# Memory K/V projections run as 512-column two-head jobs, with the last HGRN head's `mul` products all on VectorE

A Trainium2 kernel in Tile, reviewed for correctness before it was run.

## The reference

~~~python
import math
import jax, jax.numpy as jnp
from jax import lax
import numpy as np
D_MODEL = 1024
BATCH = 1
SEQ = 512
DEPTH = 1
DEC_BATCH = 1
DEC_SEQ = 64
PAST_LEN = 256
CHUNK = 64
N_MEM = 256
EPS = 1e-6
HG_HEADS = 8
HG_KD = 128
HG_VD = 128
HG_WIDTH = HG_HEADS * HG_VD
GLA_BLOCK = 16
DF_HEADS = 8
DF_HD = 64
DF_VD = 2 * DF_HD
DF_WIDTH = DF_HEADS * DF_VD
Q_BLOCK = 128
MEM_HEADS = 4
MEM_HD = 256
MEM_WIDTH = MEM_HEADS * MEM_HD
N_BRANCH = 3
BR_WIDTH = HG_WIDTH
COL_SIZES = (HG_HEADS * HG_KD, HG_HEADS * HG_KD, HG_WIDTH, HG_WIDTH,
             DF_HEADS * 2 * DF_HD, DF_HEADS * 2 * DF_HD, DF_WIDTH, DF_WIDTH,
             MEM_WIDTH, MEM_WIDTH, N_BRANCH * D_MODEL)
IN_COLS = sum(COL_SIZES)
kernel_name = 'hgrn2_diffattn_gated_streaming_encoder_step'
def rms_norm(x, g):
    xf = x.astype(jnp.float32)
    y = xf * lax.rsqrt(jnp.mean(xf * xf, axis=-1, keepdims=True) + EPS)
    return (y * g.astype(jnp.float32)).astype(x.dtype)
def split_columns(a):
    bounds = tuple(int(b) for b in np.cumsum(COL_SIZES)[:-1])
    return jnp.split(a, bounds, axis=-1)
def hgrn2_recurrence(q, k, v, logf, s0):
    B, H, T, _ = q.shape
    pad = (-T) % GLA_BLOCK
    if pad:
        pw = ((0, 0), (0, 0), (0, pad), (0, 0))
        q, k, v, logf = (jnp.pad(a, pw) for a in (q, k, v, logf))
    nb = (T + pad) // GLA_BLOCK
    def to_blocks(a):
        return jnp.moveaxis(a.reshape(B, H, nb, GLA_BLOCK, a.shape[-1]), 2, 0)
    causal = jnp.tril(jnp.ones((GLA_BLOCK, GLA_BLOCK), dtype=bool))
    def step(s, blk):
        qb, kb, vb, gb = blk
        b = jnp.cumsum(gb, axis=2)
        b_end = b[:, :, -1:, :]
        q_dec = qb * jnp.exp(b)
        k_inv = kb * jnp.exp(-b)
        att = jnp.where(causal, jnp.einsum('bhtk,bhsk->bhts', q_dec, k_inv), 0.0)
        o = jnp.einsum('bhts,bhsv->bhtv', att, vb) + jnp.einsum('bhtk,bhkv->bhtv', q_dec, s)
        s = (jnp.exp(b_end[:, :, 0, :])[..., None] * s
             + jnp.einsum('bhsk,bhsv->bhkv', kb * jnp.exp(b_end - b), vb))
        return s, o
    s_T, o = lax.scan(step, s0, tuple(to_blocks(a) for a in (q, k, v, logf)))
    o = jnp.moveaxis(o, 0, 2).reshape(B, H, nb * GLA_BLOCK, -1)[:, :, :T]
    return o, s_T
def diff_softmax_pair(q, k, v, lam, mask):
    s = jnp.einsum('bqhcd,bshcd->bhcqs', q, k).astype(jnp.float32) * (DF_HD ** -0.5)
    if mask is not None:
        s = jnp.where(mask, s, -jnp.inf)
    p = jax.nn.softmax(s, axis=-1)
    a = p[:, :, 0] - lam * p[:, :, 1]
    return jnp.einsum('bhqs,bshv->bqhv', a.astype(v.dtype), v)
def diff_attention_prompt(q, k, v, lam):
    B, T = q.shape[:2]
    nqb = T // Q_BLOCK
    q_blocks = jnp.moveaxis(q.reshape(B, nqb, Q_BLOCK, DF_HEADS, 2, DF_HD), 1, 0)
    k_chunk = jnp.arange(T) // CHUNK
    def one_block(args):
        qi, i = args
        q_chunk = (i * Q_BLOCK + jnp.arange(Q_BLOCK)) // CHUNK
        mask = k_chunk[None, :] <= q_chunk[:, None]
        return diff_softmax_pair(qi, k, v, lam, mask)
    o = lax.map(one_block, (q_blocks, jnp.arange(nqb)))
    return jnp.moveaxis(o, 0, 1).reshape(B, T, DF_HEADS, DF_VD)
def memory_kv(mem, g_mem, w_mkv, g_mk):
    B, N, _ = mem.shape
    k, v = jnp.split(rms_norm(mem, g_mem) @ w_mkv, 2, axis=-1)
    k = rms_norm(k.reshape(B, N, MEM_HEADS, MEM_HD), g_mk)
    return k, v.reshape(B, N, MEM_HEADS, MEM_HD)
def memory_attention(q, k, v):
    s = jnp.einsum('bthd,bnhd->bhtn', q, k).astype(jnp.float32) * (MEM_HD ** -0.5)
    p = jax.nn.softmax(s, axis=-1)
    return jnp.einsum('bhtn,bnhd->bthd', p.astype(v.dtype), v)
def encoder_layer(x, s0, past_k, past_v, mem_k, mem_v, lb, lam_init,
                  g_norm, w_in, g_hg_out, g_dq, g_dk, lam_q1, lam_k1, lam_q2, lam_k2,
                  g_dsub, g_mq, w_branch, w_out):
    B, T, _ = x.shape
    f32 = jnp.float32
    xn = rms_norm(x, g_norm)
    hq, hf, hi, za, dq, dk, dv, zb, mq, zm, gr = split_columns(xn @ w_in)
    hf = hf.astype(f32)
    logf = jnp.log(lb + (1.0 - lb) * jax.nn.sigmoid(hf))
    hk = (1.0 - lb) * jax.nn.sigmoid(-hf)
    def heads(a):
        return a.astype(f32).reshape(B, T, HG_HEADS, -1).transpose(0, 2, 1, 3)
    o_hg, s_new = hgrn2_recurrence(heads(hq), heads(hk), heads(hi), heads(logf), s0.astype(f32))
    y_a = rms_norm(o_hg.transpose(0, 2, 1, 3), g_hg_out).reshape(B, T, HG_WIDTH).astype(x.dtype)
    q = rms_norm(dq.reshape(B, T, DF_HEADS, 2, DF_HD), g_dq)
    k = rms_norm(dk.reshape(B, T, DF_HEADS, 2, DF_HD), g_dk)
    v = dv.reshape(B, T, DF_HEADS, DF_VD)
    lam = (jnp.exp(jnp.sum(lam_q1.astype(f32) * lam_k1.astype(f32)))
           - jnp.exp(jnp.sum(lam_q2.astype(f32) * lam_k2.astype(f32))) + lam_init)
    if past_k is None:
        o_df = diff_attention_prompt(q, k, v, lam)
    else:
        k_all = jnp.concatenate([past_k.astype(k.dtype), k], axis=1)
        v_all = jnp.concatenate([past_v.astype(v.dtype), v], axis=1)
        o_df = diff_softmax_pair(q, k_all, v_all, lam, None)
    y_b = (rms_norm(o_df, g_dsub) * (1.0 - lam_init)).reshape(B, T, DF_WIDTH)
    q_m = rms_norm(mq.reshape(B, T, MEM_HEADS, MEM_HD), g_mq)
    y_m = memory_attention(q_m, mem_k.astype(x.dtype), mem_v.astype(x.dtype)).reshape(B, T, MEM_WIDTH)
    gates = jax.nn.sigmoid(gr.astype(f32)).astype(x.dtype).reshape(B, T, N_BRANCH, D_MODEL)
    h = 0
    for n, (y_n, z_n) in enumerate(((y_a, za), (y_b, zb), (y_m, zm))):
        h = h + gates[:, :, n] * ((y_n * jax.nn.silu(z_n)) @ w_branch[n])
    y = x + h @ w_out
    return y, s_new, k, v
def setup_inputs(seed: int = 0) -> dict:
    key = jax.random.key(seed)
    ks = jax.random.split(key, 26)
    def nrm(k, shape, scale=1.0):
        return scale * jax.random.normal(k, shape, jnp.float32)
    def gain(k, shape):
        return 1.0 + 0.02 * jax.random.normal(k, shape, jnp.float32)
    return {
        'x_prompt': nrm(ks[0], (BATCH, SEQ, D_MODEL)),
        'x_sample': nrm(ks[1], (DEC_BATCH, DEC_SEQ, D_MODEL)),
        'mem_prompt': nrm(ks[2], (BATCH, N_MEM, D_MODEL)),
        'cache_diff_k': nrm(ks[3], (DEPTH, DEC_BATCH, PAST_LEN, DF_HEADS, 2, DF_HD)),
        'cache_diff_v': nrm(ks[4], (DEPTH, DEC_BATCH, PAST_LEN, DF_HEADS, DF_VD)),
        'cache_mem_k': nrm(ks[5], (DEPTH, DEC_BATCH, N_MEM, MEM_HEADS, MEM_HD)),
        'cache_mem_v': nrm(ks[6], (DEPTH, DEC_BATCH, N_MEM, MEM_HEADS, MEM_HD)),
        'state_hgrn': nrm(ks[7], (DEPTH, DEC_BATCH, HG_HEADS, HG_KD, HG_VD), 0.3),
        'g_norm': gain(ks[8], (DEPTH, D_MODEL)),
        'w_in': nrm(ks[9], (DEPTH, D_MODEL, IN_COLS), D_MODEL ** -0.5),
        'hg_lb_logits': nrm(ks[10], (DEPTH + 1, HG_HEADS * HG_KD), 0.1),
        'g_hg_out': gain(ks[11], (DEPTH, HG_VD)),
        'g_dq': gain(ks[12], (DEPTH, DF_HD)),
        'g_dk': gain(ks[13], (DEPTH, DF_HD)),
        'lam_q1': nrm(ks[14], (DEPTH, DF_HD), 0.1),
        'lam_k1': nrm(ks[15], (DEPTH, DF_HD), 0.1),
        'lam_q2': nrm(ks[16], (DEPTH, DF_HD), 0.1),
        'lam_k2': nrm(ks[17], (DEPTH, DF_HD), 0.1),
        'g_dsub': gain(ks[18], (DEPTH, DF_VD)),
        'g_mem': gain(ks[19], (DEPTH, D_MODEL)),
        'w_mkv': nrm(ks[20], (DEPTH, D_MODEL, 2 * MEM_WIDTH), D_MODEL ** -0.5),
        'g_mq': gain(ks[21], (DEPTH, MEM_HD)),
        'g_mk': gain(ks[22], (DEPTH, MEM_HD)),
        'w_branch': nrm(ks[23], (DEPTH, N_BRANCH, BR_WIDTH, D_MODEL), BR_WIDTH ** -0.5),
        'w_out': nrm(ks[24], (DEPTH, D_MODEL, D_MODEL), D_MODEL ** -0.5),
    }
def reference(x_prompt, x_sample, mem_prompt, cache_diff_k, cache_diff_v, cache_mem_k, cache_mem_v,
              state_hgrn, g_norm, w_in, hg_lb_logits, g_hg_out, g_dq, g_dk, lam_q1, lam_k1,
              lam_q2, lam_k2, g_dsub, g_mem, w_mkv, g_mq, g_mk, w_branch, w_out):
    lower_bounds = jnp.cumsum(jax.nn.softmax(hg_lb_logits.astype(jnp.float32), axis=0), axis=0)
    s0_prompt = jnp.zeros((x_prompt.shape[0], HG_HEADS, HG_KD, HG_VD), jnp.float32)
    h_p, h_s = x_prompt, x_sample
    st_p, st_s, dk_p, dv_p, dk_s, dv_s, mk_p, mv_p = ([] for _ in range(8))
    for l in range(DEPTH):
        lam_init = 0.8 - 0.6 * math.exp(-0.3 * l)
        shared = (lower_bounds[l], lam_init, g_norm[l], w_in[l], g_hg_out[l], g_dq[l], g_dk[l],
                  lam_q1[l], lam_k1[l], lam_q2[l], lam_k2[l], g_dsub[l], g_mq[l], w_branch[l], w_out[l])
        mem_k, mem_v = memory_kv(mem_prompt, g_mem[l], w_mkv[l], g_mk[l])
        h_p, s_p, k_p, v_p = encoder_layer(h_p, s0_prompt, None, None, mem_k, mem_v, *shared)
        h_s, s_s, k_s, v_s = encoder_layer(h_s, state_hgrn[l], cache_diff_k[l], cache_diff_v[l],
                                           cache_mem_k[l], cache_mem_v[l], *shared)
        st_p.append(s_p)
        st_s.append(s_s)
        dk_p.append(k_p)
        dv_p.append(v_p)
        dk_s.append(k_s)
        dv_s.append(v_s)
        mk_p.append(mem_k)
        mv_p.append(mem_v)
    return (h_p, h_s, jnp.stack(st_p), jnp.stack(st_s), jnp.stack(dk_p), jnp.stack(dv_p),
            jnp.stack(dk_s), jnp.stack(dv_s), jnp.stack(mk_p), jnp.stack(mv_p))
_first_inputs = setup_inputs
def setup_inputs(seed=0):
    import zlib
    import numpy as np
    out = dict(_first_inputs(seed))
    spreads = {}
    factors = {'g_norm': 2.71,
     'g_hg_out': 8.0,
     'g_dq': 8.0,
     'g_dk': 2.804,
     'lam_q1': 8.0,
     'g_dsub': 8.0,
     'g_mem': 2.819,
     'g_mq': 8.0,
     'g_mk': 3.151}
    for name, (base, spread) in spreads.items():
        noise = np.random.default_rng([zlib.crc32(name.encode()), seed]).standard_normal(out[name].shape)
        drawn = base * np.exp(spread * noise) if base else spread * noise
        out[name] = __import__('jax').numpy.asarray(drawn.astype(out[name].dtype))
    for name, factor in factors.items():
        out[name] = (out[name] * factor).astype(out[name].dtype)
    return out
_narrow_inputs = setup_inputs
def setup_inputs(seed=0):
    out = dict(_narrow_inputs(seed))
    wider = {'cache_diff_k': 12.0,
     'cache_diff_v': 12.0,
     'g_hg_out': 3.87,
     'lam_q1': 3.23,
     'g_dsub': 5.48}
    for name, times in wider.items():
        mean = out[name].mean()
        out[name] = (mean + times * (out[name] - mean)).astype(out[name].dtype)
    return out
_drawn_inputs = setup_inputs
def setup_inputs(seed=0):
    import zlib
    import numpy as np
    out = dict(_drawn_inputs(seed))
    spreads = {}
    factors = {'lam_q1': 49.88}
    for name, (base, spread) in spreads.items():
        noise = np.random.default_rng([zlib.crc32(name.encode()), seed]).standard_normal(out[name].shape)
        drawn = base * np.exp(spread * noise) if base else spread * noise
        out[name] = __import__('jax').numpy.asarray(drawn.astype(out[name].dtype))
    for name, factor in factors.items():
        out[name] = (out[name] * factor).astype(out[name].dtype)
    return out
~~~

## The kernel before

This version passed the check below.

Parts that the change does not touch are left out, as marked.

~~~python
from collections import deque
from contextlib import ExitStack
import numpy as np
import concourse.bacc as bacc
import concourse.bass as bass
import concourse.tile as tile
from concourse import mybir
from concourse._compat import with_exitstack
from concourse.bass_utils import run_bass_kernel_spmd
from concourse.masks import make_identity
F32 = mybir.dt.float32
F32R = mybir.dt.float32r
I32 = mybir.dt.int32
AF = mybir.ActivationFunctionType
ALU = mybir.AluOpType
AX = mybir.AxisListType.X
PSUM = bass.MemoryType.PSUM
P = 128
D = 1024
NK = D // P
T = 512
TS = 64
TT = T + TS
TH = TT // 2
NT = T // P
SLOT = TT + 2
EPS = 1e-6
LAM_INIT = 0.2
NEG = -1e30
KP = 640
KB = 160
K64, Q64 = 256, 512
CW = 256
NRAW = 3
NUNIT = 8
HQ, HF, HI, ZA, DQ, DK, DV, ZB, MQ, ZM, GR = [1024 * i for i in range(11)]
class Slots:
# ... lines 38 to 43 left out
    def get(self, dt=F32):
        i = self.free.popleft()
        self.n += 1
        t = self.pools[i].tile([P, SLOT], dt, tag=f"slot{i}", name=f"slot{i}_{self.n}")
# ... lines 48 to 52 left out
def encoder_step(ctx, tc, ins, outs):
    nc = tc.nc
    ve, se, ge, pe, sy = nc.vector, nc.scalar, nc.gpsimd, nc.tensor, nc.sync
    I = ins
    (y_p, y_s, st_p, st_s, dk_p, dv_p, dk_s, dv_s, mk_p, mv_p) = outs
    def pool(name, bufs, **kw):
        return ctx.enter_context(tc.tile_pool(name=name, bufs=bufs, **kw))
# ... lines 60 to 69 left out
    abanks = deque(psx.tile([P, 512], F32, name=f"abank{i}") for i in range(5))
# ... lines 71 to 80 left out
    def dbank():
        return psd.tile([P, 512], F32, tag="d", name=nm("d"))
    def small(w, tag, parts=P, bufs=2, dt=F32, pool=None):
        return (pool or sm).tile([parts, w], dt, tag=tag, name=nm(tag), bufs=bufs)
    srows = {}
    HS0, HS1 = slice(0, TS), slice(TS, P)
    def sample_rows(key, w=CW, n=2, rows=HS0):
        ts = srows.setdefault(key, [])
        if len(ts) < n:
            ts.append((cst if rows is HS0 else hpool).tile([P, w], F32, name=nm("pad" + key)))
# ... lines 91 to 94 left out
    ident = cst.tile([P, P], F32, name="ident")
    make_identity(nc, ident)
    nhalf = cst.tile([P, 24], F32, name="nhalf")
    ge.memset(nhalf, -0.5)
    xh = xp.tile([P, NK, TT], F32R, name="xh")
    xl = xp.tile([P, NK, TT], F32R, name="xl")
    xs2 = xp.tile([P, NK, 2 * TS], F32R, name="xs2")
    NBASE = 32
    NMORE = 15
# ... lines 104 to 116 left out
    class Job:
        def __init__(self, src, c0, kind, evac, name, pre=None, lhs=None):
            self.src, self.c0, self.kind, self.evac, self.name, self.pre, self.lhs = src, c0, kind, evac, name, pre, lhs
            self.raw, self.gate, self.last, self.up, self.dst, self.n = [], None, False, False, None, None
    class Unit:
        def __init__(self, width):
            tile = lambda tag: whls.tile([P, 512], F32R, tag=tag, name=nm(tag)).rearrange("p (k c) -> p k c", c=width)
# ... lines 124 to 126 left out
    LO_GE = 16
# ... lines 128 to 135 left out
    def load_next(limit):
# ... lines 137 to 142 left out
        r = raws.tile([P, 4 * CW], F32, tag="raw", name=nm("raw")).rearrange("p (k c) -> p k c", c=w)
# ... lines 144 to 146 left out
        return True
    def conv_next(limit, now=False):
        if not ops or ops[0][0] >= limit or len(jobs[ops[0][0]].raw) <= ops[0][1]:
            return False
# ... lines 151 to 154 left out
    def plan(i, j):
# ... lines 156 to 158 left out
        def read(kh):
            halves[base + kh][2] -= 1
        def split(src, width, kh, now, eng=None, wait=0, free=None):
            u = Unit(width)
            units.append(u)
# ... lines 164 to 197 left out
        else:
# ... lines 199 to 206 left out
            def op_t2(now):
                t1 = add("t1", part(0, 0), part(0, 1), ve)
                t2 = add("t2", sums["t1"], part(1, 1), ve)
                sums["slots"] = t1, t2, add("t3", part(0, 1), part(1, 1), ve)
                for kh in (0, 1, 0, 1):
                    read(kh)
                split(sums["t2"], P, None, now, ve, 1)
            def op_t1(now):
                t4 = add("t4", sums["t2"], part(1, 0), ve)
                slot2 = sums["slots"][1]
                later(2, lambda: slots.put(slot2))
# ... lines 218 to 227 left out
    def mms(j):
# ... lines 229 to 234 left out
        def done():
            for u in j.units:
                u.done = True
        if j.kind == "S":
            yield from strassen(j, unit)
        elif j.kind == "T":
            hi, lo = j.lhs()
            def group(blk, half, ps, k0, k1):
                sl = slice(half * TH, (half + 1) * TH)
# ... lines 244 to 252 left out
                if k1 == NK:
                    u.done = half == 1
                    later(1, lambda: j.evac(blk, half, ps[:, 0:TH]))
                yield
            groups = [(blk, half) for blk in range(2) for half in range(2)]
# ... lines 258 to 271 left out
        elif j.kind == "W":
            hi, lo, st, ntok = j.lhs()
            def tiles(ts, last):
                pss = [dbank() for _ in ts]
                c = 0
                for k in range(NK):
                    u = unit(k)
                    for t, ps in zip(ts, pss):
                        if t == "s":
                            todo = [(st[:, k, :], u.hi), (st[:, k, :], u.lo)]
                        else:
                            sl = slice(t * P, (t + 1) * P)
                            todo = [(hi(k)[:, sl], u.hi), (hi(k)[:, sl], u.lo), (lo(k)[:, sl], u.hi)]
                        for n, (x, w) in enumerate(todo):
                            pe.matmul(out=ps, lhsT=x, rhs=w[:, 0, :], start=(k == 0 and n == 0), stop=(k == NK - 1 and n == len(todo) - 1))
                            c += 1
                            if c % 6 == 0 and k < NK - 1:
                                yield
                    u.done = last
                for t, ps in zip(ts, pss):
                    if t == "s":
                        other = slots.get()
                        later(1, lambda ps=ps: se.activation(out=other[HS0, 0:512], in_=ps[HS1], func=AF.Copy))
                        later(2, lambda ps=ps: (j.evac("s", ps[HS0], other[HS0, 0:512]), slots.put(other)))
                    else:
                        later(1, lambda t=t, ps=ps: j.evac(t, ps))
                yield
            yield from tiles([0, 1], False)
            yield from tiles([2, "s"] if j.last else [2], False)
            yield from tiles([3] if j.last else [3, "s"], True)
            done()
        else:
            hi, lo, st, ntok = j.lhs()
            def prompt(t2):
                ps = dbank()
                for t in range(2):
                    sl = slice((2 * t2 + t) * P, (2 * t2 + t + 1) * P)
                    n = 0
                    for k in range(NK):
                        u = unit(k // 2)
                        for x, w in ((hi, u.hi), (hi, u.lo), (lo, u.hi)):
                            pe.matmul(out=ps[:, t * CW : (t + 1) * CW], lhsT=x(k)[:, sl], rhs=w[:, k % 2, :], start=(n == 0), stop=(n == 23))
                            n += 1
                            if n == 12 or (n == 24 and t == 0):
                                yield
                later(1, lambda: j.evac(t2, ps))
                yield
            def sample():
                ps = dbank()
                n = 0
                for k in range(NK):
                    u = unit(k // 2)
                    for w in (u.hi, u.lo):
                        pe.matmul(out=ps[:, 0:CW], lhsT=st[:, k, :], rhs=w[:, k % 2, :], start=(n == 0), stop=(n == 15))
                        n += 1
                other = small(CW, "lower", P)
                to, of = (HS1, HS0) if j.up else (HS0, HS1)
                later(1, lambda: se.activation(out=other[to], in_=ps[of, 0:CW], func=AF.Copy))
                later(2, lambda: j.evac("s", ps[to, 0:CW], other[to]))
                yield
            if st is not None and j.last:
                yield from sample()
            for t2 in range(ntok // 2):
                yield from prompt(t2)
            if st is not None and not j.last:
                yield from sample()
            done()
    XS = []
# ... lines 340 to 347 left out
    def build_XS():
        X = XS[0]
# ... lines 350 to 352 left out
        for k2 in range(2):
# ... lines 354 to 371 left out
            tt(ve, s4, s4, l12)
            for n, x in enumerate((s1, s2, s3, s4)):
                hi, lo = (X[:, hl, n, 2 * k2 : 2 * k2 + 2, :] for hl in range(2))
                se.activation(out=hi, in_=x, func=AF.Copy)
# ... lines 376 to 383 left out
    def strassen(j, unit):
        if not cmb:
            cmb.extend(slots.get() for _ in range(3))
        a, b, c = [cmb[i][:, odd[0] * TH : (odd[0] + 1) * TH] for i in range(3)]
        odd[0] ^= 1
# ... lines 389 to 391 left out
        def neg(blk, half, place, in0, in1):
            to = out(blk, half, place)
            ve.scalar_tensor_tensor(out=to, in0=in0, scalar=-1.0, in1=in1, op0=ALU.mult, op1=ALU.subtract)
            later(1, lambda: j.evac(blk, half, to))
        def pos(blk, half, place, ps, x):
            to = out(blk, half, place)
            add(to, ps, x)
            later(1, lambda: j.evac(blk, half, to))
        copy = lambda to, ps: se.activation(out=to, in_=ps, func=AF.Copy)
        order = (("A11", 0, 1, lambda ps: copy(a, ps)),
                 ("S2", 1, 1, lambda ps: add(a, ps, a)),
                 ("S1", 2, 1, lambda ps: copy(c, ps)),
                 ("A12", 0, 0, lambda ps: j.evac(0, 0, ps)),
                 ("S3", 1, 2, lambda ps: (add(b, ps, a), neg(1, 1, c, c, b))),
                 ("S4", 2, 0, lambda ps: neg(1, 0, a, ps, a)),
# ... lines 407 to 431 left out
    active = deque()
    def push(gen, rate):
        active.append([gen, rate, 0.0])
    tick = [0]
# ... lines 436 to 466 left out
    NV = 48
# ... lines 468 to 472 left out
    cols = cst.tile([P, NV], F32, name="cols")
    gk_b = cst.tile([P, 64], F32, name="gk_b")
# ... lines 475 to 487 left out
    lb = cst.tile([P, 8], F32, name="lb")
    oml = cst.tile([P, 8], F32, name="oml")
    ghg = cst.tile([P, 1], F32, name="ghg")
    gds = cst.tile([P, 1], F32, name="gds")
    gmq = cst.tile([P, 2], F32, name="gmq")
    gdq = cst.tile([P, 1], F32, name="gdq")
    nlam = cst.tile([P, 1], F32, name="nlam")
    def prep_vectors():
# ... lines 496 to 500 left out
        mx = cst.tile([P, 8], F32, name="mx")
        e0 = cst.tile([P, 8], F32, name="e0")
        e1 = cst.tile([P, 8], F32, name="e1")
# ... lines 504 to 516 left out
        sx = cst.tile([P, 2], F32, name="sx")
# ... lines 518 to 573 left out
    y_d = {n: [drams.tile([P, TT], F32, name=f"y{n}_{h}") for h in range(8 if n == 2 else 6)] for n in range(3)}
# ... lines 575 to 615 left out
    def gate_jobs(z0, store, kind="S"):
        def evac(blk, half, ps):
            if blk not in store:
                store[blk] = slots.get()
            silu2(store[blk][:, half * TH : (half + 1) * TH], ps)
        return Job(w_in, z0, kind, evac, "z", lhs=xT)
    def nat_evac(store, key, rows=HS0):
        def evac(t2, ps, lower=None):
            if t2 == "s":
                s = sample_rows(key if rows is HS0 else "up" + key, rows=rows)
# ... lines 626 to 642 left out
    def finish_heads(n, ob, ons, ohp, j, gcol, z, r0=None):
# ... lines 644 to 647 left out
        o3 = on[:, 0:512].rearrange("p (a b) -> p a b", a=4)
        src = ob
        if r0 is not None:
            se.activation(out=on[:, 0:512], in_=ob, func=AF.Copy)
            src = on[:, 0:512]
            r2 = small(4, "r2", bufs=3)
            ve.tensor_tensor(out=r2, in0=r0, in1=r0, op=ALU.mult)
            put(ob)
            yield
        se.activation(out=sq[:, 0:512], in_=src, func=AF.Square)
        yield
        ve.tensor_reduce(out=ss[:, 0:4], in_=sq[:, 0:512].rearrange("p (a b) -> p a b", a=4), axis=AX, op=ALU.add)
# ... lines 660 to 667 left out
        if r0 is not None:
            ve.tensor_tensor(out=rs[:, 0:4], in0=rs[:, 0:4], in1=r0, op=ALU.mult)
        ve.tensor_tensor(out=o3, in0=src.rearrange("p (a b) -> p a b", a=4), in1=rs[:, 0:4].unsqueeze(2).to_broadcast([P, 4, P]), op=ALU.mult)
        if r0 is None:
            put(ob)
# ... lines 673 to 693 left out
    hpool = hstack.enter_context(tc.tile_pool(name="hgrn", bufs=1))
    Kb = hpool.tile([P, 5 * KP], F32, name="Kb")
    m16 = hpool.tile([P, TT], F32, name="m16")
    fs = hpool.tile([P, TT], F32, name="fs")
    m8 = hpool.tile([P, 2, 36], F32, name="m8")
    cmask = hpool.tile([P, P], I32, name="cmask")
    attS = hpool.tile([P, T], F32, name="attS")
    attSs = hpool.tile([P, P], F32, name="attSs")
    kETs = hpool.tile([P, P], F32, name="kETs")
    qdS = hpool.tile([P, P], F32, name="qdS")
# ... lines 704 to 709 left out
        ge.memset(m8[:, 1, 35:36], 1.0)
        ge.memset(fs, 0.0)
        ge.memset(attS, 0.0)
        for x in (attSs, kETs, qdS):
            ge.memset(x, 0.0)
        ge.memset(Kb.rearrange("p (b x) -> p b x", x=KB)[:, :, 32:64], 0.0)
        one = slots.get()
        ge.memset(one[:, 0:P], 1.0)
        ge.affine_select(out=one[:, 0:P], in_=one[:, 0:P], pattern=[[1, P]], compare_op=ALU.is_ge, fill=0.0, base=0, channel_multiplier=-1)
        ve.tensor_copy(cmask, one[:, 0:P])
        slots.put(one)
    def b32(ap):
        return ap.rearrange("p (b s) -> p b s", s=32)
    def hgrn(hp, j, A):
        h = 2 * hp + j
        while ("ready", j) not in A:
            yield
        f, k, q = A["f", j], A["k", j], A["q", j]
        z = A["z"][j]
        v = [A["v", t2][:, 0:512].rearrange("p (t c) -> p t c", t=2)[:, :, j * P : (j + 1) * P] for t2 in range(2)]
        vs = A["vs"][:, j * P : (j + 1) * P]
        s0 = A["s0"]
        vt = lambda c: v[c // 2][:, c % 2, :]
        F, R, qp = slots.get(), slots.get(), slots.get()
        F5, R5, q5, k5, qp5 = (b32(x[:, 0:TT]) for x in (F, R, q, k, qp))
        fsj = fs
        lo, up = slice(0, 16), slice(16, 32)
        def mul(out, a, b, e=ve):
            e.tensor_tensor(out=out, in0=a, in1=b, op=ALU.mult)
        def bc(ap, w):
            return ap.unsqueeze(len(ap.shape)).to_broadcast(list(ap.shape) + [w])
        ve.tensor_copy(fsj[:, 0::16], f[:, 0:TT:16])
        ve.tensor_tensor_scan(out=F[:, 0:TT], data0=f[:, 0:TT], data1=fsj, initial=0.0, op0=ALU.mult, op1=ALU.max)
        yield
        ve.tensor_tensor_scan(out=R[:, 0:TT][:, ::-1], data0=f[:, 1 : TT + 1][:, ::-1], data1=m16[:, ::-1], initial=0.0, op0=ALU.mult, op1=ALU.max)
        slots.put(f)
        U = small(40, "U", pool=hpool)
        X = small(36, "X", pool=hpool)
        Y = small(36, "Y", pool=hpool)
        Bl = small(18, "Bl", pool=hpool)
        Tc = small(5, "Tc", pool=hpool)
        c2 = small(8, "c2", pool=hpool)
        X4 = small(16, "X4", pool=hpool).rearrange("p (c i) -> p c i", i=4)
        ge.memset(U[:, 0:1], 1.0)
        ge.memset(U[:, 37:38], 1.0)
        ge.tensor_copy(U[:, 1:37], F[:, 15:TT:16])
        yield
        Dg = Kb.rearrange("p (b x) -> p b x", x=KB)[:, 0:18, 0:32]
        mul(Dg[:, :, lo], k5[:, :, lo], R5[:, :, lo])
        mul(qp5[:, :, up], q5[:, :, up], F5[:, :, up])
        yield
        ve.reciprocal(out=R5[:, :, lo], in_=R5[:, :, lo])
        yield
        ve.tensor_tensor_scan(out=X, data0=U[:, 0:36], data1=m8[:, 0, :], initial=0.0, op0=ALU.mult, op1=ALU.max)
        ve.tensor_tensor_scan(out=Y[:, ::-1], data0=U[:, 2:38][:, ::-1], data1=m8[:, 1, :][:, ::-1], initial=0.0, op0=ALU.mult, op1=ALU.max)
        H, E = U[:, 1:37:2], U[:, 2:38:2]
# ... lines 766 to 806 left out
        def part(c, i, r0, o0):
            pe.matmul(out=a1[o0 : o0 + 64, (c % NT) * P + 32 * i : (c % NT) * P + 32 * i + 32],
                      lhsT=Kb[:, c * KP + i * P + r0 : c * KP + i * P + r0 + 64],
                      rhs=qp[:, c * P + 32 * i : c * P + 32 * i + 32], start=True, stop=True)
        for c in range(NT):
            for i in (0, 2, 1, 3):
                part(c, i, 64 * (i // 2), 64 * (i // 2))
            if c < 2:
                part(NT, c, 0, 64)
            pe.matmul(out=a1[0:64, c * P + 64 : (c + 1) * P], lhsT=Kc[:, c, K64 : K64 + 64], rhs=Kc[:, c, Q64 : Q64 + 64], start=True, stop=True)
        ge.tensor_copy(qdS[:, 0:TS], qd[:, T:TT])
        yield
# ... lines 819 to 845 left out
        S = slots.get()
# ... lines 847 to 874 left out
    def hgrn_jobs(hp):
        A = {"z": {}}
        c0 = hp * CW
        def load_s0():
            s0 = hpool.tile([P, 2, P], F32, tag="s0", name=nm("s0"), bufs=2)
# ... lines 880 to 966 left out
    D_COMB, D_TR, D_VAL = 4, 6, 8
    def diff_prep_q(A):
        while "qs" not in A:
            yield
        yield from norm_groups([A["q", 0], A["q", 1]], A["qs"][0:TS], 64)
    def diff_prep_k(A, hp):
        while "ks" not in A:
            yield
# ... lines 975 to 982 left out
    def diff_pair(hp, A):
# ... lines 984 to 988 left out
        S1, S2 = slice(320, 448), slice(384, 512)
        def transposes(key, j, ps):
            for t in range(NT):
                pe.transpose(ps[:, t * P : (t + 1) * P], A[key, t // 2][:, (t % 2) * CW + j * P : (t % 2) * CW + (j + 1) * P], ident)
        def build_q(j):
            QA = st["QA"] = slots.get(F32R), slots.get(F32R)
# ... lines 995 to 1005 left out
        def build_k(j):
            KD, KL = st["KD"], st["KL"] = (slots.get(F32R), slots.get(F32R)), (slots.get(F32R), slots.get(F32R))
# ... lines 1008 to 1023 left out
        def build_s(j):
            SD = st["SD"] = slots.get(F32R), slots.get(F32R)
# ... lines 1026 to 1048 left out
        def scores(j, i, m):
# ... lines 1050 to 1057 left out
            if smp:
                SD = st["SD"][m]
# ... lines 1060 to 1062 left out
            else:
                QA, KD, KL = st["QA"][m], st["KD"][m], st["KL"][m]
# ... lines 1065 to 1131 left out
        for j, y0 in ((0, 0), (1, 14)):
            for d, fn in enumerate((build_q, build_k, build_s)):
                todo.setdefault(y0 + 2 * d, []).append((4, fn, (j,)))
            for i in range(NT + 1):
                for rank, (d, fn) in enumerate(((D_VAL, values), (D_TR, transp), (D_COMB, combine), (0, lambda j, i: scores(j, i, 0)),
                                                (1, lambda j, i: scores(j, i, 1)))):
                    todo.setdefault(y0 + 7 + 2 * i + d, []).append((rank, fn, (j, i)))
        for y in range(max(todo) + 1):
            for _, fn, args in sorted(todo.get(y, []), key=lambda e: e[0]):
                g = fn(*args)
                if g is not None:
                    yield from g
            yield
    def diff_cache(hp, A):
        c0 = hp * CW
        ck, cv = A["ck"], A["cv"] = slots.get(), slots.get()
        sy.dma_start(out=ck[:, 0:512].rearrange("p (t c) -> p t c", t=2),
# ... lines 1149 to 1151 left out
    def diff_jobs(hp):
        A = {"z": {}}
        c0 = hp * CW
        def ev_v(t2, ps, lower=None, base_ev=nat_evac(A, "v")):
            base_ev(t2, ps, lower)
            if t2 == "s":
                sy.dma_start(out=dv_s[0, 0].rearrange("t h e -> t (h e)")[:, c0 : c0 + CW], in_=A["vs"][0:TS])
            else:
                sy.dma_start(out=dv_p[0, 0].rearrange("(t p) h e -> p t (h e)", p=P)[:, 2 * t2 : 2 * t2 + 2, c0 : c0 + CW],
                             in_=A["v", t2][:, 0:512].rearrange("p (t c) -> p t c", t=2))
        jq = Job(w_in, DQ + c0, "N", nat_evac(A, "q"), "dq", lhs=xN)
        jk = Job(w_in, DK + c0, "N", nat_evac(A, "k"), "dk", lhs=xN, pre=lambda: push(diff_prep_q(A), 1.0))
        jv = Job(w_in, DV + c0, "N", ev_v, "dv", lhs=xN, pre=lambda: push(diff_prep_k(A, hp), 1.0))
        jz = gate_jobs(ZB + c0, A["z"])
        return A, [jq, jk, jv, jz]
    mT = {}
    def mem_prep():
# ... lines 1169 to 1187 left out
        for t in range(2):
            for s in range(2):
                ve.tensor_scalar(out=mt[t][s][:, 0:512], in0=mt[t][s][:, 0:512], scalar1=rsm[:, t : t + 1], scalar2=None, op0=ALU.mult)
        memx.extend(mt)
        yield
    memx = []
    def mem_transposes():
# ... lines 1195 to 1208 left out
                se.activation(out=hi, in_=ps[:, kk * CW : (kk + 1) * CW], func=AF.Copy, scale=g)
                ve.scalar_tensor_tensor(out=lo, in0=ps[:, kk * CW : (kk + 1) * CW], scalar=g, in1=hi.bitcast(F32), op0=ALU.mult, op1=ALU.subtract)
            put(ps)
        for a, b in mt:
            slots.put(a, b)
        yield
        for key, x in mT.items():
            sy.dma_start(out=mT_d[key], in_=x[:, 0:512].bitcast(F32))
            slots.put(x)
        mT.clear()
    mT_d = {(hl, k2): drams.tile([P, 512], F32, name=f"mT{hl}{k2}") for hl in "hl" for k2 in range(4)}
    def mT_load():
        for key, src in mT_d.items():
            x = mT[key] = slots.get(F32R)
            sy.dma_start(out=x[:, 0:512].bitcast(F32), in_=src)
    mN = lambda: (*((lambda k, hl=hl: mT[hl, k // 2][:, k % 2 * CW : (k % 2 + 1) * CW]) for hl in "hl"), None, 2)
    gmk = []
    mem_d = {x: [drams.tile([P, 2, CW], F32, name=f"mem{x}{h}") for h in range(4)] for x in "kv"}
    def mem_k_prep(h, mk):
        yield from norm_256([mk], gain=gmk[0][:, 0:256])
        if h == 3:
            slots.put(gmk[0])
        src = mk[:, 0:512].rearrange("p (t c) -> p t c", t=2)
        sy.dma_start(out=mem_d["k"][h], in_=src)
        sy.dma_start(out=mk_p[0, 0].rearrange("(t p) h c -> p t h c", p=P)[:, :, h, :], in_=src)
        slots.put(mk)
        yield
    def mem_jobs_kv(h):
        def ev_k(t2, ps, lower=None):
            mk = slots.get()
            se.activation(out=mk[:, 0:512], in_=ps, func=AF.Copy)
            push(mem_k_prep(h, mk), 1.0)
        def ev_v(t2, ps, lower=None):
            v = slots.get()
            se.activation(out=v[:, 0:512], in_=ps, func=AF.Copy)
            src = v[:, 0:512].rearrange("p (t c) -> p t c", t=2)
            sy.dma_start(out=mem_d["v"][h], in_=src)
            sy.dma_start(out=mv_p[0, 0].rearrange("(t p) h c -> p t h c", p=P)[:, :, h, :], in_=src)
            slots.put(v)
        return [Job(w_mkv, h * CW, "N", ev_k, "mk", lhs=mN), Job(w_mkv, D + h * CW, "N", ev_v, "mv", lhs=mN)]
    def mem_kv(h, A):
        mk, mv = slots.get(), slots.get()
        for x, s in (("k", mk), ("v", mv)):
            sy.dma_start(out=s[:, 0:512].rearrange("p (t c) -> p t c", t=2), in_=mem_d[x][h])
        for _ in range(4):
            yield
        A["mv"] = split_slot(mv)
        ps = yield from bank()
        for b in range(2):
            for t in range(2):
                pe.transpose(ps[:, b * 256 + t * P : b * 256 + (t + 1) * P], mk[:, t * CW + b * P : t * CW + (b + 1) * P], ident)
        yield
        hi, lo = slots.get(F32R), slots.get(F32R)
        se.activation(out=hi[:, 0:512], in_=ps, func=AF.Copy)
        slots.put(mk)
        yield
        ve.tensor_tensor(out=lo[:, 0:512], in0=ps, in1=hi[:, 0:512].bitcast(F32), op=ALU.subtract)
        put(ps)
        for _ in range(2):
            yield
        A["mkT"] = hi, lo
        yield
    qsT = []
    qs_read = set()
    mq_d = [[drams.tile([P, 2, CW], F32, name=f"mq{h}_{t2}") for t2 in range(2)] + [drams.tile([TS, CW], F32, name=f"mqs{h}")] for h in range(4)]
    def mem_job_q(h2):
        def evac(t, ps, lower=None):
            s = slots.get()
            r = P
            if t == "s":
                r = TS
                ve.tensor_tensor(out=s[0:TS, 0:512], in0=ps, in1=lower, op=ALU.add)
            else:
                se.activation(out=s[:, 0:512], in_=ps, func=AF.Copy)
            for n in range(2):
                to = mq_d[2 * h2 + n]
                sy.dma_start(out=to[2] if t == "s" else to[t // 2][:, t % 2, :], in_=s[0:r, n * CW : (n + 1) * CW])
            slots.put(s)
        return Job(w_in, MQ + h2 * 512, "W", evac, "mq", lhs=xN)
    def mem_q_prep(h, A):
        for t2 in range(2):
            A["q", t2] = slots.get()
            sy.dma_start(out=A["q", t2][:, 0:512].rearrange("p (t c) -> p t c", t=2), in_=mq_d[h][t2])
        A["qs"] = sample_rows("q")
        sy.dma_start(out=A["qs"][0:TS], in_=mq_d[h][2])
# ... lines 1294 to 1321 left out
        if not qsT:
            qsT.append(cst.tile([P, 2 * P], F32, name="qsT"))
# ... lines 1324 to 1334 left out
    def mem_head(h, A):
        st = {}
        while not all(x in A for x in ("mkT", "ckT", "mv")):
            yield
        for _ in range(3):
# ... lines 1340 to 1343 left out
        def scores(i):
            R = P
# ... lines 1346 to 1369 left out
        def normalise(i):
            R = P
# ... lines 1372 to 1454 left out
    r_d = [drams.tile([P, TT], F32, name=f"r_{b}") for b in range(8)]
    h_d = {n: [drams.tile([P, TT], F32, name=f"h{n}_{b}") for b in range(8)] for n in (0, 2)}
    g_d = {n: [drams.tile([P, TT], F32, name=f"g{n}_{b}") for b in range(8)] for n in (1, 2)}
# ... lines 1458 to 1476 left out
    def gr_jobs(n, kinds="SSSS"):
        out = []
        for c in range(4):
            def dst(blk, half, c=c):
# ... lines 1481 to 1483 left out
                return gates[b][:, half * TH : (half + 1) * TH]
            def evac(blk, half, src, c=c, dst=dst):
                b = 2 * c + blk
                sl = slice(half * TH, (half + 1) * TH)
# ... lines 1488 to 1501 left out
    def branch_jobs(n):
        out = []
        for c in range(4):
            def evac(blk, half, ps, c=c):
                b = 2 * c + blk
                sl = slice(half * TH, (half + 1) * TH)
# ... lines 1508 to 1515 left out
                ve.scalar_tensor_tensor(out=g[:, sl], in0=g[:, sl], scalar=1.0, in1=ps, op0=ALU.add, op1=ALU.mult)
                ve.tensor_tensor(out=h2[b][:, sl], in0=h2[b][:, sl], in1=g[:, sl], op=ALU.add)
                def f1():
                    if n == 1:
                        se.activation(out=xh[:, b, sl], in_=h2[b][:, sl], func=AF.Copy)
                        later(1, f2)
                    if half == 1:
# ... lines 1523 to 1525 left out
                def f2():
                    ve.tensor_tensor(out=xl[:, b, sl], in0=h2[b][:, sl], in1=xh[:, b, sl].bitcast(F32), op=ALU.subtract)
                    if half == 1:
                        se.activation(out=xs2[:, b, 0:TS], in_=xh[:, b, T:TT].bitcast(F32), func=AF.Copy)
                        ve.tensor_copy(xs2[:, b, TS : 2 * TS], xl[:, b, T:TT].bitcast(F32))
                        slots.put(h2.pop(b))
                later(1, f1)
            j = Job(w_br[n], c * CW, "T", evac, f"br{n}", lhs=yTT(n))
            j.n = n
            if n:
# ... lines 1536 to 1553 left out
    def out_jobs():
        out = []
        for c0 in (0, 512):
            xr = {}
            def pre(c0=c0, xr=xr):
                for t in (*range(NT), "s"):
                    xr[t] = slots.get()
                    r, src = (TS, I["x_sample"][0]) if t == "s" else (P, I["x_prompt"][0, t * P : (t + 1) * P, :])
                    sy.dma_start(out=xr[t][0:r, 0:512], in_=src[:, c0 : c0 + 512])
            def evac(t, ps, lower=None, c0=c0, xr=xr):
                x = xr[t]
                if t == "s":
                    x = x[0:TS, 0:512]
                    ve.scalar_tensor_tensor(out=x, in0=ps, scalar=0.5, in1=x, op0=ALU.mult, op1=ALU.add)
                    ve.scalar_tensor_tensor(out=x, in0=lower, scalar=0.5, in1=x, op0=ALU.mult, op1=ALU.add)
                    sy.dma_start(out=y_s[0][:, c0 : c0 + 512], in_=x)
                else:
# ... lines 1571 to 1573 left out
                slots.put(xr[t])
            out.append(Job(w_out, c0, "W", evac, "wo", lhs=xN, pre=pre))
        return out
    def after(n, gen):
        for _ in range(n):
            yield
        yield from gen
    LAST_A, LAST_B = 1.1, 1.25
    seq = []
    late = []
    def push_hgrn(hp, A):
        rate = LAST_A if hp == 3 else 1.0
        push(hgrn(hp, 0, A), rate)
        push(after(12, hgrn(hp, 1, A)), rate)
    for hp in range(4):
        A, js = hgrn_jobs(hp)
        if late:
            before(js[0], late.pop())
        late.append(lambda hp=hp, A=A: push_hgrn(hp, A))
        seq += js
    def y_hurry(n=2):
        hurry[0] = n
    def mem_start():
        gmk.append(slots.get())
        sy.dma_start(out=gmk[0][:, 0:256], in_=I["g_mk"][0].partition_broadcast(P))
    def early_y(n, m=6):
        spare[n] = m
    def end_hgrn():
        while due:
            weave()
        hstack.close()
        XS.append(mstack.enter_context(tc.tile_pool(name="sums", bufs=1)).tile([P, 2, 4, 4, TH], F32R, name="XS"))
    mstack = ExitStack()
    js = [mem_job_q(n) for n in range(2)]
    before(js[0], late.pop())
    before(js[0], lambda: early_y(0))
    seq += js
    br = branch_jobs(0)
    br[0].gate = end_hgrn
    before(br[1], lambda: push(build_XS(), 1.0))
    before(br[3], lambda: later(4, mT_load))
    seq += br
    kv = [j for h in range(4) for j in mem_jobs_kv(h)]
    gr = gr_jobs(0) + gr_jobs(2) + gr_jobs(1, "SSST")
    before(kv[0], lambda: (y_free(0), mem_start()))
    for c in range(4):
        seq += kv[2 * c : 2 * c + 1] + gr[c : c + 1] + kv[2 * c + 1 : 2 * c + 2]
    MA = [{"z": {}} for h in range(4)]
    zs = [gate_jobs(ZM + h * CW, MA[h]["z"]) for h in range(4)]
    def mem_next(h):
        if h < 4:
            push(after(A_Q if h else 0, mem_q_prep(h, MA[h])), 1.0)
            push(after(A_KV if h else 0, mem_kv(h, MA[h])), 1.0)
        if h:
            push(mem_head(h - 1, MA[h - 1]), 1.0)
    A_Q, A_KV = 2, 9
    before(zs[0], lambda: (slots.put(*mT.values()), push(y_splits(2), 1.0)))
    for h in range(4):
        before(zs[h], lambda h=h: mem_next(h))
    DA = [diff_jobs(hp) for hp in range(4)]
    DJ = [js for _, js in DA]
    seq += [zs[0], gr[4], zs[1], gr[5], gr[6], zs[2], gr[7], gr[8], zs[3], DJ[0][0], DJ[0][1]]
    before(DJ[0][2], lambda: mem_next(4))
    def push_pair(hp):
        push(diff_pair(hp, DA[hp][0]), LAST_B if hp == 3 else 1.0)
    def xs_end():
        cmb_free()
        mstack.close()
        slots.add(ctx.enter_context(tc.tile_pool(name="more", bufs=1)), NMORE)
        spare[2] = 5
    for hp in range(4):
        before(DJ[hp][2], lambda hp=hp: diff_cache(hp, DA[hp][0]))
    before(DJ[0][2], lambda: push(y_splits(1), 1.0))
    before(DJ[3][0], lambda: later(3, xs_end))
    for hp, j in enumerate((DJ[0][3], DJ[1][3], DJ[3][3])):
        before(j, lambda hp=hp: push_pair(hp))
    seq += [DJ[0][2], gr[9], DJ[0][3], gr[10]] + DJ[1][0:3] + [DJ[1][3]] + DJ[2][0:2] + [DJ[2][3], DJ[2][2], DJ[3][3]] + DJ[3][0:3]
    br = branch_jobs(2)
    br[0].gate = lambda: None
    before(br[0], lambda: push_pair(3))
    before(br[1], lambda: early_y(1, 14))
    seq += br + [gr[11]]
    before(gr[11], lambda: (y_free(2), early_y(1, 6)))
    br = branch_jobs(1)
    br[0].gate = lambda: None
    seq += br
    js = out_jobs()
    js[-1].last = True
    before(js[0], drain)
    before(js[0], lambda: y_free(1))
    seq += js
    jobs.extend(seq)
    for i, j in enumerate(jobs):
        plan(i, j)
    with tc.manual_schedule():
        one, ga, gb = slots.get(), slots.get(), slots.get()
        ve.memset(one[0:1, 0:P], 1.0)
        se.activation(out=one[0:1, 0:P], in_=one[0:1, 0:P], func=AF.Copy)
        for i, g in enumerate((ga, gb)):
            se.dma_start(out=g[0:1, 0:512], in_=I["g_norm"][:, 512 * i : 512 * i + 512])
        load_x(0)
# ... lines 1675 to 1680 left out
        for g in (ga, gb):
            gn.append(abanks.popleft())
            pe.matmul(out=gn[-1], lhsT=one[0:1, 0:P], rhs=g[0:1, 0:512], start=True, stop=True)
        slots.put(one, ga, gb)
        prep_x(0)
        while conv_next(1, True):
            pass
        push(y_splits(0), 1.0)
        sq = prep_x(1, 0)
        prep_xT(0, sq)
        prep_x(1, 1)
        def rest():
# ... lines 1693 to 1718 left out
            yield from mem_transposes()
        push(rest(), 1.0)
        run_jobs()
        drain()
_INS = ["x_prompt", "x_sample", "mem_prompt", "cache_diff_k", "cache_diff_v", "cache_mem_k", "cache_mem_v", "state_hgrn", "g_norm", "w_in",
        "hg_lb_logits", "g_hg_out", "g_dq", "g_dk", "lam_q1", "lam_k1", "lam_q2", "lam_k2", "g_dsub", "g_mem", "w_mkv", "g_mq", "g_mk",
        "w_branch", "w_out"]
_OUTS = [(1, 512, 1024), (1, 64, 1024), (1, 1, 8, 128, 128), (1, 1, 8, 128, 128), (1, 1, 512, 8, 2, 64), (1, 1, 512, 8, 128),
         (1, 1, 64, 8, 2, 64), (1, 1, 64, 8, 128), (1, 1, 256, 4, 256), (1, 1, 256, 4, 256)]
def kernel(**inputs):
    nc = bacc.Bacc("TRN2", target_bir_lowering=False, num_devices=1)
    arrays, ins = {}, {}
    for name in _INS:
        a = np.ascontiguousarray(inputs[name])
        arrays[f"in_{name}_dram"] = a
        ins[name] = nc.dram_tensor(f"in_{name}_dram", a.shape, mybir.dt.from_np(a.dtype), kind="ExternalInput").ap()
    outs = [nc.dram_tensor(f"out_{i}_dram", s, F32, kind="ExternalOutput").ap() for i, s in enumerate(_OUTS)]
# ... lines 1736 to 1740 left out
~~~

## The change

The memory key and value projections move from eight 256-column jobs to four 512-column jobs, each covering two heads. The wide job kind learns to stop after two token tiles, since the memory has only 256 rows, and to release its weight units during that single pass. Each evacuation scatters a token tile into two per-head slots, and the two heads' key normalisations are staggered by four steps. In the final HGRN head, elementwise products otherwise given to GpSimd go to VectorE to shorten the tail.

~~~diff
--- before.py
+++ after.py
@@ -295,11 +295,12 @@
                         later(2, lambda ps=ps: (j.evac("s", ps[HS0], other[HS0, 0:512]), slots.put(other)))
                     else:
                         later(1, lambda t=t, ps=ps: j.evac(t, ps))
                 yield
-            yield from tiles([0, 1], False)
-            yield from tiles([2, "s"] if j.last else [2], False)
-            yield from tiles([3] if j.last else [3, "s"], True)
+            yield from tiles([0, 1], ntok == 2)
+            if ntok > 2:
+                yield from tiles([2, "s"] if j.last else [2], False)
+                yield from tiles([3] if j.last else [3, "s"], True)
             done()
         else:
             hi, lo, st, ntok = j.lhs()
             def prompt(t2):
@@ -733,9 +734,11 @@
         F, R, qp = slots.get(), slots.get(), slots.get()
         F5, R5, q5, k5, qp5 = (b32(x[:, 0:TT]) for x in (F, R, q, k, qp))
         fsj = fs
         lo, up = slice(0, 16), slice(16, 32)
+        last = (hp, j) == (3, 1)
         def mul(out, a, b, e=ve):
+            e = ve if last else e
             e.tensor_tensor(out=out, in0=a, in1=b, op=ALU.mult)
         def bc(ap, w):
             return ap.unsqueeze(len(ap.shape)).to_broadcast(list(ap.shape) + [w])
         ve.tensor_copy(fsj[:, 0::16], f[:, 0:TT:16])
@@ -1232,21 +1235,29 @@
         sy.dma_start(out=mem_d["k"][h], in_=src)
         sy.dma_start(out=mk_p[0, 0].rearrange("(t p) h c -> p t h c", p=P)[:, :, h, :], in_=src)
         slots.put(mk)
         yield
-    def mem_jobs_kv(h):
-        def ev_k(t2, ps, lower=None):
-            mk = slots.get()
-            se.activation(out=mk[:, 0:512], in_=ps, func=AF.Copy)
-            push(mem_k_prep(h, mk), 1.0)
-        def ev_v(t2, ps, lower=None):
-            v = slots.get()
-            se.activation(out=v[:, 0:512], in_=ps, func=AF.Copy)
-            src = v[:, 0:512].rearrange("p (t c) -> p t c", t=2)
-            sy.dma_start(out=mem_d["v"][h], in_=src)
-            sy.dma_start(out=mv_p[0, 0].rearrange("(t p) h c -> p t h c", p=P)[:, :, h, :], in_=src)
-            slots.put(v)
-        return [Job(w_mkv, h * CW, "N", ev_k, "mk", lhs=mN), Job(w_mkv, D + h * CW, "N", ev_v, "mv", lhs=mN)]
+    def mem_jobs_kv(h2):
+        def ev(key):
+            got = []
+            def evac(t, ps, lower=None):
+                if t == 0:
+                    got.extend((slots.get(), slots.get()))
+                for n in range(2):
+                    se.activation(out=got[n][:, t * CW : (t + 1) * CW], in_=ps[:, n * CW : (n + 1) * CW], func=AF.Copy)
+                if t == 0:
+                    return
+                for n, x in enumerate(got):
+                    h = 2 * h2 + n
+                    if key == "k":
+                        push(after(4 * n, mem_k_prep(h, x)), 1.0)
+                    else:
+                        src = x[:, 0:512].rearrange("p (t c) -> p t c", t=2)
+                        sy.dma_start(out=mem_d["v"][h], in_=src)
+                        sy.dma_start(out=mv_p[0, 0].rearrange("(t p) h c -> p t h c", p=P)[:, :, h, :], in_=src)
+                        slots.put(x)
+            return evac
+        return [Job(w_mkv, n * D + h2 * 512, "W", ev(key), "m" + key, lhs=mN) for n, key in enumerate("kv")]
     def mem_kv(h, A):
         mk, mv = slots.get(), slots.get()
         for x, s in (("k", mk), ("v", mv)):
             sy.dma_start(out=s[:, 0:512].rearrange("p (t c) -> p t c", t=2), in_=mem_d[x][h])
@@ -1612,13 +1623,13 @@
     br[0].gate = end_hgrn
     before(br[1], lambda: push(build_XS(), 1.0))
     before(br[3], lambda: later(4, mT_load))
     seq += br
-    kv = [j for h in range(4) for j in mem_jobs_kv(h)]
+    kv = [j for h2 in range(2) for j in mem_jobs_kv(h2)]
     gr = gr_jobs(0) + gr_jobs(2) + gr_jobs(1, "SSST")
     before(kv[0], lambda: (y_free(0), mem_start()))
     for c in range(4):
-        seq += kv[2 * c : 2 * c + 1] + gr[c : c + 1] + kv[2 * c + 1 : 2 * c + 2]
+        seq += [kv[c], gr[c]]
     MA = [{"z": {}} for h in range(4)]
     zs = [gate_jobs(ZM + h * CW, MA[h]["z"]) for h in range(4)]
     def mem_next(h):
         if h < 4:
~~~

## The check

The check is the build for the chip, then a run in the instruction-level simulator with its race detector on. The run must end, and the outputs must be finite and agree with the reference within bounds. The ways it can end:

A. it passes
B. a data race: two accesses to the same memory (SBUF, PSUM or DRAM) that nothing orders, a PSUM bank conflict among them
C. a semaphore race: a wait that different increments can meet, or an increment or clear that is not ordered with a wait and can change what the wait sees
D. deadlock or hang: instructions wait on each other for ever, whether the build finds the cycle, the simulator stops, or the run times out
E. NaN or inf turns up in an output or on the way
F. wrong values: finite, but they differ from the reference by more than the check allows
G. a read of memory that was never written or still holds another tile's data, or an access out of bounds
H. the build refuses the kernel: no space, an operand or instruction that the hardware rules do not allow, or a check of the builder such as low-precision accumulation
I. the chip stops the program with an error

## The review, before the run

**Wide job with two token tiles.** `mN` returns `None, 2`, so `tiles([0, 1], ntok == 2)` runs with `last=True` and the other passes are skipped. `st` is touched only for `t == "s"`, so the `None` is never indexed. The old narrow path ran `ntok // 2` double tiles over the 512 prompt rows, so `xN` must carry 4. The `MQ` and `w_out` jobs therefore still make all three passes.

**Weight units.** Each k uses `unit(k)` and `w[:, 0, :]`, one 512-wide unit per k, as existing wide jobs do. `u.done = last` follows both tiles' matmuls for that k, so no unit is released before its last reader is emitted. Demand is 6 matmuls and one unit per yield. The narrow job used 12 matmuls and, on average, one unit per yield. Total pacing is unchanged: 4 × 8 yields against 8 × 4.

**Columns and layout.** `n * D + h2 * 512` gives K at 0 and 512, and V at 1024 and 1536. Columns `n * CW` of the bank belong to head `2 * h2 + n`. Token tile t goes to `got[n][:, t * CW : ...]`, matching the `"p (t c)"` view used by the stores and `mem_kv`. `hi(k)[:, sl]` stays inside the 256-column slice for t = 0 and 1.

**PSUM.** Two `dbank()` tiles are open at once, as wide jobs already did. Each bank holds one accumulation group, with `start` only at k = 0, n = 0. Evacuation is `later(1)` followed by a yield, so both reads are emitted before the bank rotation returns. The next job is now a Strassen job, but the rotation is the same.

**Evacuation order.** Tile 1 needs the slots obtained by tile 0. Both callbacks are queued for the same tick in order 0, 1. This is safe if `later` keeps insertion order; its body is not shown. `got` is created per `ev(key)` call, so jobs do not share it.

**Slots.** A K evacuation holds two slots instead of one, plus normalisation scratch for up to two overlapping heads. In this region `mT` holds 8, `cmb` 3 and `gmk` 1. Weight sums take perhaps 4 and gates about 6, so roughly 22 of 32. `y_free(0)` has just released the branch-0 splits. Three or four extra should fit. V slots are returned in the same callback, after their DMAs are emitted.

**Overlapping normalisations.** `after(4 * n, ...)` starts the second head four steps later at the same rate. At most two instances should share the small tags, whose default is `bufs=2`. Head 3 returns `gmk[0]`. Head 2 runs ahead of it by four steps, so its last use of the gain comes first.

**Lifetimes downstream.** `kv[3]` is followed by `gr[3]`, then `zs[0]`, whose hook returns `mT`. All `mT` reads are emitted by then. `mem_kv(0)` also starts there, well after the stores into `mem_d`, and DRAM tiles are tracked.

**HGRN change.** `e = ve if last else e` only moves a product from GpSimd to VectorE. GpSimd cannot reach PSUM, per the Trainium skill's "PSUM — Partial Sum Buffer", so the moved products have only SBUF operands. The visible operands start at partition 0, so no quadrant mismatch shows. Tile still generates the semaphores, and the arithmetic stays an fp32 product.

**Numerics.** The same three hi/lo terms are summed over k in the same order.

**Least trusted place.** The slot and small-buffer peak while two `mem_k_prep` generators overlap a Strassen job deserves the least trust, because `Slots.get` pops from a finite deque and the `norm_256` body is not shown. A shortfall would appear at build time. The estimate leaves several slots spare.

Chances: A 84%, B 2%, C 1%, D 4%, E 1%, F 2%, G 2%, H 4%, I 0%.

Forecast: A

## The result

The version passed the check. It also gave the right result on a Trainium2 chip.

## Which parts matter

Each of these was run through the same check:

- the change without its part at lines 299 to 301 (from `yield from tiles([0, 1], False)`) of the kernel before: was refused by the build ("IndexError: slice (Some(256), Some(384), None) for dimension 1 is out of range [0, 256] for [128, 256] /   line 1731, in encoder_step: run_jobs() /   line 459, in run_jobs: for s, _ in enumerate(mms(j)):")
- the change without its part at lines 737 to 738 (from `def mul(out, a, b, e=ve):`) of the kernel before: passed the check
- the change without its part at lines 1236 to 1248 (from `def mem_jobs_kv(h):`) of the kernel before: was refused by the build ("IndexError: pop from an empty deque /   line 424, in <lambda>: later(1, lambda ps=ps, then=then: then(ps)) /   line 405, in <lambda>: ("A12", 0, 0, lambda ps: j.evac(0, 0, ps)),")

## Why

**Two-tile pass of the wide job.** `mN` hands back `None, 2`, and its lambdas cut a 256-column window, `mT[hl, k // 2][:, k % 2 * CW : (k % 2 + 1) * CW]`. Token tiles 0 and 1 fill it exactly. Tile 2 would ask for columns 256 to 384. The run without `if ntok > 2:` shows this: the build stopped with "slice (Some(256), Some(384), None) for dimension 1 is out of range". The guard is required. It also keeps `st`, which is `None` here, away from the `"s"` branch.

**Weight units.** `tiles([0, 1], ntok == 2)` sets `u.done = last` for each k after both tiles' matmuls on that unit. With `False` here, `done()` would still release the units at the end. The existing `MQ` jobs also keep all eight units through two passes, and `NUNIT = 8`. That slip would probably cost only prefetch overlap (not run).

**Pacing.** A two-tile wide job issues 6 matmuls per k. It yields after seven of the eight k steps and once at the end, 8 yields in all. A narrow memory job yields 4 times. Four wide jobs and eight narrow jobs both give 32 yields, so the total number of yields is unchanged.

**PSUM.** The narrow job put two accumulation groups side by side in one bank, one after the other. The wide job gives each token tile its own bank with one group, started only at `k == 0 and n == 0`. Interleaving the two tiles is therefore safe. A second `start` in a shared bank would clear the first group's bits, as the Trainium skill's "PSUM — Partial Sum Buffer" describes. The wide jobs on `xN` already held two `dbank()` tiles at once.

**Scatter into heads.** Bank columns `n * CW` belong to head `2 * h2 + n`, and token tile t goes to columns `t * CW` of `got[n]`. That is the `"p (t c)"` layout the stores use. Both halves are copied before the `return` guard lets tile 1 store or push. Storing at tile 0 would have read half-unwritten slots (not run).

**Slots.** K evacuation holds two slots per job, and `mem_k_prep` returns them. Head 3 also returns `gmk[0]`. It is started four steps after head 2, so head 2's last use of the gain should come earlier; the `norm_256` body that uses the gain is not printed.

The run with the old `mem_jobs_kv` under the new lists ended in "pop from an empty deque". The printed frames do not name the deque; the evacuation in `gate_jobs` takes its slot with `slots.get()`, so the slot pool is the likely one. The code shows at least two differences in that variant that bear on slots. It builds four narrow jobs for heads 0 and 1 only, so `if h == 3: slots.put(gmk[0])` never runs and one slot is lost. It also gives 16 yields instead of 32, so later jobs arrive sooner. What emptied the pool, and in which Strassen job, the traceback does not settle. It suggests that a schedule close to this one can run out of slots.

**Last HGRN head.** `e = ve if last else e` changes only the engine of a product. The kernel without it also passed, so the pass does not depend on it. Its value would be speed, which no run shows.

**Not settled.** The bodies of `Slots`, `later`, `plan` and `norm_256` are left out above, wholly or in part. The true slot peak, the spare units and the depth of the small-tile sharing are known only to be sufficient.

## On a chip

This version also gave the right result on a Trainium2 chip. In general a simulator pass may leave open a hang between two unwaited VectorE instructions when one has two SBUF inputs starting in different quadrants; the Trainium skill's "VectorE: DVE Perf Modes" states the hang, and nothing shown says whether the simulator models it. The printed calls of `mul` name no engine, so they ran on VectorE before too; the calls that the change moves are among the lines left out, and the start partitions of their operands cannot be read here.

## The review in hindsight

The forecast was right. The steps that decided it were reading `None, 2` from `mN`, seeing that the later passes are skipped, and matching bank columns and token tiles to the `"p (t c)"` view. The left-out runs confirm the first of these: without the guard, the slice leaves the 256-column window.

The pacing count, 4 × 8 against 8 × 4 yields, also holds.

One real flaw is the slot argument. "Roughly 22 of 32" and "The estimate leaves several slots spare" came partly from guesses such as "perhaps 4" and "about 6", with no peak over time. A close variant, with one slot never returned and 16 fewer yields, emptied a deque, most likely this one. The review was right to give this place the least trust and to say that a shortfall would appear at build time, but its figure for the margin rested on those guesses. Its remark on the visible operands of the HGRN products also proves little, since no moved product is printed.

## What to carry to other kernels

When a shared job kind is reused for a shorter operand, check every pass against that operand's extent; here the unguarded third tile was refused as an out-of-range slice. When jobs are merged, check the list that builds them, the head indices and the release conditions together, because a condition such as `h == 3` may be the only place a buffer is returned. In a hand-woven schedule with a finite slot pool, count yields before and after as well as slots: a variant that changed both most likely ran the pool dry.
